# A change to a kernel

A Trainium2 kernel in Tile. Each change is traced through the code before it is run; then its result is given, and at the end why.

## The inputs

From the reference program:

~~~python
D_MODEL = 2048
BATCH = 1
SEQ = 512
DEPTH = 2
HEAD_DIM = 128
N_HEADS_A = D_MODEL // HEAD_DIM
N_KV_A = 4
ROT_DIM = HEAD_DIM // 4
IDX_HEADS = 16
IDX_DIM = 64
IDX_ROT = IDX_DIM // 4
TOPK_MAX = 256
N_HEADS_B = D_MODEL // HEAD_DIM
N_KV_B = 4
BLOCK_Q = 128
PLE_DIM = 256
ROPE_THETA = 500000.0
LN_EPS = 1e-5
N_A_LAYERS = DEPTH // 2
N_B_LAYERS = DEPTH - N_A_LAYERS
ALPHA = (2.0 * DEPTH) ** 0.25
BETA = (8.0 * DEPTH) ** -0.25
WIDTH_A = N_HEADS_A * HEAD_DIM
KVW_A = N_KV_A * HEAD_DIM
SPLITS_A = tuple(int(c) for c in np.cumsum([WIDTH_A, KVW_A, KVW_A, WIDTH_A, IDX_HEADS * IDX_DIM, IDX_DIM]))
COLS_A = WIDTH_A + 2 * KVW_A + WIDTH_A + IDX_HEADS * IDX_DIM + IDX_DIM + IDX_HEADS
WIDTH_B = N_HEADS_B * HEAD_DIM
KVW_B = N_KV_B * HEAD_DIM
kernel_name = "yoco_dsa_stickbreaking_deepnorm_ple"
_drawn_inputs = setup_inputs
def setup_inputs(seed: int = 0) -> dict:
    key = jax.random.key(seed)
    ks = jax.random.split(key, 12)
    nrm = jax.random.normal
    x = nrm(ks[0], (BATCH, SEQ, D_MODEL), jnp.float32)
    p = nrm(ks[1], (DEPTH, BATCH, SEQ, PLE_DIM), jnp.float32)
    positions = jnp.broadcast_to(jnp.arange(SEQ, dtype=jnp.int32)[None, :], (BATCH, SEQ))
    w_in_a = nrm(ks[2], (N_A_LAYERS, D_MODEL, COLS_A), jnp.float32) * D_MODEL ** -0.5
    w_o_a = nrm(ks[3], (N_A_LAYERS, WIDTH_A, D_MODEL), jnp.float32) * (WIDTH_A ** -0.5 * BETA)
    w_kv_b = nrm(ks[4], (D_MODEL, 2 * KVW_B), jnp.float32) * D_MODEL ** -0.5
    w_in_b = nrm(ks[5], (N_B_LAYERS, D_MODEL, 2 * WIDTH_B), jnp.float32) * D_MODEL ** -0.5
    w_o_b = nrm(ks[6], (N_B_LAYERS, WIDTH_B, D_MODEL), jnp.float32) * (WIDTH_B ** -0.5 * BETA)
    ln_g = 1.0 + 0.02 * nrm(ks[7], (DEPTH, D_MODEL), jnp.float32)
    ln_b = 0.02 * nrm(ks[8], (DEPTH, D_MODEL), jnp.float32)
    w_ple = nrm(ks[9], (DEPTH, PLE_DIM, D_MODEL), jnp.float32) * PLE_DIM ** -0.5
    w_ple_gate = nrm(ks[10], (DEPTH, D_MODEL, D_MODEL), jnp.float32) * D_MODEL ** -0.5
    return {"x": x, "p": p, "positions": positions, "w_in_a": w_in_a, "w_o_a": w_o_a,
            "w_kv_b": w_kv_b, "w_in_b": w_in_b, "w_o_b": w_o_b, "ln_g": ln_g, "ln_b": ln_b,
            "w_ple": w_ple, "w_ple_gate": w_ple_gate}
def setup_inputs(seed=0):
    import zlib
    import numpy as np
    out = dict(_drawn_inputs(seed))
    spreads = {}
    factors = {}
    for name, (base, spread) in spreads.items():
        noise = np.random.default_rng([zlib.crc32(name.encode()), seed]).standard_normal(out[name].shape)
        drawn = base * np.exp(spread * noise) if base else spread * noise
        out[name] = __import__('jax').numpy.asarray(drawn.astype(out[name].dtype))
    for name, factor in factors.items():
        out[name] = (out[name] * factor).astype(out[name].dtype)
    return out
~~~

## The kernel

This version passes the check below. Parts that the changes do not touch are left out, as marked.

~~~python
import math
from collections import deque
from contextlib import ExitStack
import concourse.bass as bass
import concourse.tile as tile
from concourse import mybir
from concourse._compat import with_exitstack
from concourse.masks import make_identity
F32 = mybir.dt.float32
F32R = mybir.dt.float32r
I32 = mybir.dt.int32
AF = mybir.ActivationFunctionType
ALU = mybir.AluOpType
PSUM = bass.MemoryType.PSUM
DRAM = bass.MemoryType.DRAM
T = 512
H = T // 2
D = 2048
NK = D // 128
NSEL = 128
# ... lines 21 to 25 left out
C_Q, C_K, C_V, C_G, C_IQ, C_IK = 0, 2048, 2560, 3072, 5120, 6144
# ... lines 27 to 33 left out
for _ in range(3):
# ... lines 35 to 37 left out
def run(gen):
    for _ in gen:
        pass
def steps(gen, n):
    for _ in range(n):
        next(gen, None)
# ... lines 44 to 46 left out
    for i, _ in enumerate(main, 1):
# ... lines 48 to 75 left out
):
# ... lines 77 to 101 left out
    top = ctx.enter_context(tc.tile_pool(name="top", bufs=1))
    ctx.enter_context(tc.tile_pool(name="edge", bufs=1, side="right")).tile([128, 24], F32, name="edge")
    dram = ctx.enter_context(tc.tile_pool(name="dram", bufs=1, space=DRAM))
    psum = ctx.enter_context(tc.tile_pool(name="psum", bufs=1, space=PSUM))
# ... lines 106 to 108 left out
        return psum.tile([128, 512], F32, name=name, tag=f"bank{(i + shift[0]) % 8}")
    def split(hi, lo, src, eng=dve):
# ... lines 111 to 123 left out
    F = [top.tile([128, 4, T], F32, name=f"f{c}") for c in range(4)]
# ... lines 125 to 128 left out
    for _ in range(8):
# ... lines 130 to 132 left out
    units = []
    def add_job(src, c0, n=512, nk=NK, strassen=False):
# ... lines 135 to 149 left out
    def next_raw():
        while sent[0] < len(units) and len(raws) < (6 if homes and sent[0] in kv_units else 2 if sent[0] == 3 else 4 if 5 < sent[0] < 24 else 3):
# ... lines 152 to 157 left out
                raw = top.tile([128, 2, 512], F32, name="raw", tag="raw", bufs=3)
            unit = units[sent[0]]
            if len(unit) == 1:
                _, k, n = unit[0].shape
# ... lines 162 to 166 left out
            else:
                src, a, b, c0, n = unit
# ... lines 169 to 190 left out
    class Ahead:
        def __init__(self, items, n):
            self.items, self.n, self.waiting, self.rest = items, n, deque(), 0
        def prime(self):
            while len(self.waiting) < self.n:
                it = next(self.items, None)
                if it is None:
                    break
                self.waiting.append(it)
            return self
        def __next__(self):
            self.prime()
            if self.rest:
                self.rest -= 1
                return self.waiting.popleft()
            it = next(self.items, None)
            if it is not None:
                self.waiting.append(it)
            return self.waiting.popleft()
    class Fed:
        def __init__(self, ahead):
            self.items, self.waiting = ahead.items, ahead.waiting
# ... lines 213 to 218 left out
        def __next__(self):
            return self.waiting.popleft()
    def weight_parts():
        return tuple(top.tile([128, 512], F32R, name=n, tag=n, bufs=3) for n in ("wh", "wl"))
# ... lines 223 to 239 left out
    def first_items():
        def stream(k2):
# ... lines 242 to 248 left out
            if k2 in (2, 3):
                half = slice(64 * (k2 - 2), 64 * (k2 - 1))
# ... lines 251 to 259 left out
        for k2 in range(NK // 2):
            for c in range(2):
# ... lines 262 to 264 left out
                for a in range(2):
                    wh, wl = weight_parts()
                    if k2 == c == 0:
                        cuts = ((NSEL, T), (0, H), (H, T)) if a == 0 else ((0, T),) * 2
                        for n, (lo, hi) in enumerate(cuts):
                            parts, src = (plain(8 * a), x) if n == 0 else ((wh, wl), raw)
# ... lines 271 to 295 left out
    def gemm_w(items, get, banks, n=512, order=range(NK)):
# ... lines 297 to 336 left out
    def paced(fn, *args):
        was, pinned[0] = pinned[0], True
        fn(*args)
        pinned[0] = was
# ... lines 341 to 346 left out
    def pumped_at(gen, when):
        for i, _ in enumerate(gen):
            if bg and i in when:
                one()
            yield
    def pumped(gen, every=1):
        for i, _ in enumerate(gen):
# ... lines 354 to 359 left out
    def strassen_items(widths, wp, places=None):
        units = [n for n in widths for _ in range(NK // 2)]
# ... lines 362 to 381 left out
                wh = top.tile([128, 512], F32R, name="wh", tag="wh", bufs=3)
# ... lines 383 to 393 left out
    def added_items(src, columns, places, wp, sent_ahead):
# ... lines 395 to 410 left out
        for u in range(n):
# ... lines 412 to 416 left out
            for j in range(2):
                wh = top.tile([128, 512], F32R, name="wh", tag="wh", bufs=3)
# ... lines 419 to 422 left out
                cut = slice(j * 128, (j + 1) * 128)
# ... lines 424 to 428 left out
    def kv_items(room, first, later, third=None):
# ... lines 430 to 434 left out
        def parts(src):
# ... lines 436 to 445 left out
            split(*pair, src)
# ... lines 447 to 451 left out
        for _ in range(2 if third is None else 0):
# ... lines 453 to 455 left out
        for k in range(8):
            raw = next_raw()
            s3 = temp()
            dve.tensor_tensor(s3, raw[:, 0], raw[:, 1], ALU.subtract)
            yield parts(raw[:, 0])
            yield parts(s3)
        def sums():
# ... lines 463 to 466 left out
            dve.tensor_tensor(s2, s1, r0[:, 0], ALU.subtract)
            dve.tensor_tensor(s4, r1[:, 0], s2, ALU.subtract)
# ... lines 469 to 471 left out
        for k in range(8):
            three = ready
            for n, src in enumerate(three):
                if n == 2 and k < 7:
                    ready = sums()
                yield parts(src)
    def gemm_quarters(items, products):
        for k in range(NK // 2):
            for get, outs in products:
                pinned[0] = True
                w = next(items)
                pinned[0] = False
                h, l = get(k)
                for j, out in enumerate(outs):
                    s = slice(j * 128, (j + 1) * 128)
                    mm3(out, (h[:, s], l[:, s]), w, k == 0, k == NK // 2 - 1)
                    yield
    def product_banks(first):
        return [bank((first + i) % 8, f"m{i}").rearrange("p (j t) -> p j t", j=2) for i in range(7)]
    def gemm_s(items, C3, M):
        rows = M[0].shape[1]
        for k in range(NK // 2):
            b11, t1 = ((XH[k][:, s], XL[k][:, s]) for s in (slice(0, H), slice(H, T)))
            if C3[k][0].shape[1] == 4:
                t1 = tuple(part[:, 3] for part in C3[k])
            b21, b22 = ((XH[k + 8][:, s], XL[k + 8][:, s]) for s in (slice(0, H), slice(H, T)))
            t2, t3, t4 = ((C3[k][0][:, i], C3[k][1][:, i]) for i in range(3))
            for j in range(rows):
                pinned[0] = True
                a11, a22, a12, s1, s2, s3, s4 = next(items)
                pinned[0] = False
                terms = ((a11, b11), (a12, b21), (s2, t2), (s3, t3), (s1, t1), (s4, b22), (a22, t4))
                for i, (a, b) in enumerate(terms):
                    first, final = (j == 0, j == 1) if rows == 2 else (i % 2 == 0, i % 2 == 1 or i == 6)
                    mm3(M[i][:, j], a, b, k == 0 and first, k == NK // 2 - 1 and final)
                    yield
    def quarter(x, i, j0=0, rows=2):
        j = j0 + rows * (i % 2 == 0)
        t = H * (i in (1, 2))
        return x[:, j : j + rows, t : t + H]
    def combine_added(M, dst, u):
        m1, m2, m6, m7, m5, m3, m4 = M
        c11, c22, c12, c21 = (dst(i) for i in range(4))
        pinned[0] = True
        act.activation(u, m1, AF.Copy)
        act.activation(c21, m7, AF.Copy)
        act.activation(c22, m5, AF.Copy)
        dve.tensor_tensor(c11, m2, u, ALU.add)
        dve.tensor_tensor(u, m6, u, ALU.subtract)
# ... lines 521 to 531 stand in the diff
        if u is None:
            u = wp.tile([128, 2, H], F32, name="u", tag="u", bufs=1)
        u = u[:, : m1.shape[1]]
        c11, c22, c12, c21 = (dst(i) for i in range(4))
        pinned[0] = True
        act.activation(u, m1, AF.Copy)
        act.activation(c21, m7, AF.Copy)
        act.activation(c22, m5, AF.Copy)
# ... lines 540 to 552 stand in the diff
        u, v, w = (uv[:, n : n + 2] for n in (0, 2, 4))
        z = u if z is None else z
        c11, c22, c12, c21 = (quarter(x, i) for i in range(4))
        pinned[0] = True
        act.activation(u, m1, AF.Copy)
        dve.scalar_tensor_tensor(c11, c11, ALPHA, m2, ALU.mult, ALU.add)
        act.activation(v, m7, AF.Copy)
        dve.tensor_tensor(w, m6, u, ALU.add)
        dve.tensor_tensor(c11, c11, u, ALU.add)
        act.activation(z, m5, AF.Copy)
        dve.scalar_tensor_tensor(c12, c12, ALPHA, m3, ALU.mult, ALU.add)
        dve.scalar_tensor_tensor(c21, c21, ALPHA, m4, ALU.mult, ALU.subtract)
        pinned[0] = False
        return [
            lambda: dve.tensor_tensor(v, v, w, ALU.add),
            lambda: dve.tensor_tensor(w, w, z, ALU.add),
            lambda: dve.tensor_tensor(c21, c21, v, ALU.add),
            lambda: dve.tensor_tensor(v, v, z, ALU.add),
            lambda: dve.tensor_tensor(c12, c12, w, ALU.add),
            lambda: dve.scalar_tensor_tensor(c22, c22, ALPHA, v, ALU.mult, ALU.add),
        ]
    def combine_last(wp, M, dst):
        m1, m2, m6, m7, m5, m3, m4 = M
        u = wp.tile([128, 2, H], F32, name="u", tag="u", bufs=1)
        c11, c22, c12, c21 = (dst(i) for i in range(4))
        pinned[0] = True
        act.activation(u, m1, AF.Copy)
        for out, a, b, op in (
            (c11, m2, u, ALU.add),
            (u, m6, u, ALU.add),
            (c21, m7, u, ALU.add),
            (c22, m5, c21, ALU.add),
            (c12, m5, u, ALU.add),
            (c12, m3, c12, ALU.add),
            (c21, c21, m4, ALU.subtract),
# ... lines 588 to 594 left out
    def stream_sums(k, tf, t1, C3, src=None):
        x0, x1 = src or (fblock(k), fblock(k + 8))
        b21, b22 = x1[:, 0:H], x1[:, H:T]
        def sums():
            dve.tensor_tensor(t1, x0[:, H:T], x0[:, 0:H], ALU.subtract)
            s0, s1, s2 = tf if isinstance(tf, tuple) else (tf[:, i] for i in range(3))
            dve.tensor_tensor(s1, b22, x0[:, H:T], ALU.subtract)
            dve.tensor_tensor(s0, b22, t1, ALU.subtract)
            dve.tensor_tensor(s2, s0, b21, ALU.subtract)
# ... lines 604 to 612 left out
    for k in range(8):
        units.append((xT, k, k + 8, 0, T))
        units.extend((w_in_a, k, k + 8, c, 512) for c in (C_IQ, C_IQ + 512))
# ... lines 616 to 619 left out
    kv_rows = w_in_a[:, C_K : C_K + 1024].rearrange("(k p) (a n) -> k p a n", p=128, a=2)
    for n, k in enumerate((*range(8, NK), *range(8), *PAIRS)):
        kv_units[len(units)] = n
        units.append((kv_rows[k],))
    def add_restored(src, c0, stream):
        for k in (4, 5, 6, None, 7, None, 0, 1, 2, 3):
            if k is None:
                first = 4 * (units[-1][1] == 14)
                units.append((stream.rearrange("(k p) t -> p k t", p=128)[:, first : first + 4, H:T],))
            else:
                units.append((src, 2 * k, 2 * k + 1, c0, 512))
# ... lines 631 to 640 left out
    def add_parts(src, parts, first=0):
        for i, n in enumerate(parts):
            if i >= first:
                add_job(src, sum(parts[:i]), n)
    SEVENS = (1, 2)
    def add_finish(layer, w_o):
        for c in range(3):
            add_job(w_o, c * 512, strassen=c == 0 or c in SEVENS)
        add_parts(w_o, PARTS, 3)
        for c in range(4):
            add_job(w_ple[layer], c * 512, nk=2)
        units.extend((w_ple_gate[layer], 2 * k, 2 * k + 1, BLOCKS[layer][c][0] * 128, 512) for c, k in PAIRED)
        if layer:
            for i in range(2, len(LAST_PARTS)):
                add_job(w_ple_gate[layer], sum(LAST_PARTS[:i]), LAST_PARTS[i], strassen=i < 5)
        else:
# ... lines 657 to 670 stand in the diff
    held = [dram.tile([128, 4, T], F32, name=f"held{i}") for i in range(2)]
    add_restored(w_in_b, D, x2)
    for g in range(1, 4):
        add_job(w_in_b, D + g * 512)
    add_finish(1, w_o_b)
    copies = []
    def restore(raw, k, by):
        hi, lo = XH[k][:, H:T], XL[k][:, H:T]
        if by is act or copies:
# ... lines 680 to 682 left out
        dve.tensor_tensor(lo, raw[:, k % 4], hi.bitcast(F32), ALU.subtract)
    def restored_items(between, by=dve, put=bg.extend):
        for k, n in ((0, 6), (4, 2)):
            yield from plain_items([(512, n)])
# ... lines 687 to 690 left out
        yield from plain_items([(512, 8)])
# ... lines 692 to 714 left out
    turned_keys = [dram.tile([128, 4, 128], F32, name=f"kd{g}") for g in range(4)]
# ... lines 716 to 719 left out
    def turn_blocks(blocks, src):
        out = blocks.rearrange("p b (t i) -> p b t i", t=4)
        dve.transpose(out, src.rearrange("p t (b j) -> p b t j", b=4))
    def returned(held, blocks, rows):
        nc.sync.dma_start(held, blocks)
        for b in range(4):
            yield
            nc.sync.dma_start(rows(b), held.rearrange("(a j) b n -> b j a n", a=4)[b])
# ... lines 728 to 733 left out
    ss = tc.tile_pool
# ... lines 735 to 746 left out
    held_t1 = dram.tile([128, 4, T], F32, name="heldt1")
    waiting = deque()
    held_g = {g: dram.tile([128, 4, T], F32, name=f"heldg{g}") for g in (1, 2)}
    held_q = [dram.tile([128, 4, T], F32, name=f"heldq{g}") for g in range(3)]
    def all_items():
        yield from first_items()
        yield from plain_items([(80, NK), *[(512, NK)] * 3])
    items = Ahead(all_items(), 2)
# ... lines 755 to 769 left out
    late = slice(NSEL, T)
    def index_piece(c, j, rw):
# ... lines 772 to 774 left out
        def turn():
            sw = ip.tile([128, LATE], F32, name="isw", tag="isw", bufs=2)
            dve.stream_shuffle(sw, rw, HALF_SWAP_8)
            dve.tensor_tensor(sw, sw, Si[:, late], ALU.mult)
            dve.tensor_tensor(rw, rw, Ci[:, late], ALU.mult)
            dve.tensor_tensor(rw, rw, sw, ALU.add)
        def stack():
            act.activation(sa[0:64], rw[0:64], AF.Copy)
            act.activation(sb[64:128], rw[64:128], AF.Copy)
            dve.tensor_tensor(sa[64:128], rw[0:64], sa[0:64].bitcast(F32), ALU.subtract)
# ... lines 785 to 815 left out
    gemm = first_pair(two)
    gemm = pumped_at(gemm, (*(46 + 5 * i // 2 for i in range(28)), *range(120, 128, 2)))
# ... lines 818 to 837 left out
    def topk(i):
# ... lines 839 to 844 left out
        def more():
# ... lines 846 to 888 left out
    def queries(g, where):
        banks = [bank(b, "q") for b in where]
        yield from gemm_w(items, plain, banks)
# ... lines 892 to 895 left out
        at = 4 * (g < 2)
# ... lines 897 to 899 left out
    def both():
        yield from queries(0, (4, 5, 6, 7))
        yield from queries(1, (3, 4, 5, 6))
    gemm = pumped_at(both(), (*range(0, 32, 2), *range(34, 104, 3), *range(104, 128, 2)))
# ... lines 904 to 911 left out
    for _ in index_scores():
# ... lines 913 to 917 left out
    sp = pc_.enter_context(ss(name="spa", bufs=1, side="right"))
    u, t3, t4 = (sp.tile([128, 2, T], F32, name=n) for n in ("u", "t3", "t4"))
# ... lines 920 to 926 left out
    run(gemm)
    def pair(first, name):
        return [bank((first + j) % 8, name) for j in range(2)]
    def half(row, t):
        return lambda k: (XH[k + row][:, t : t + H], XL[k + row][:, t : t + H])
    def summed(i):
        return lambda k: tuple(part[:, k] for part in CA[i])
    gemm = pumped(queries(2, (7, 0, 1, 2)), 3)
# ... lines 935 to 941 left out
    temps = [F[3][:, n] for n in range(4)] + [t3[:, n] for n in range(2)]
    kv = Ahead(kv_items([None, sp], temps[:2], temps[4:], temps[2:4]), 6)
    paced(kv.prime)
    run(gemm)
    kv.n = 4
    Kf, Vf = F[1], F[2]
    c11, c12, c21, c22 = Kf[:, 0:2], Kf[:, 2:4], Vf[:, 0:2], Vf[:, 2:4]
    rounds = [bg.pop() for _ in range(len(bg) - 2)][::-1]
    for n, k in zip((0, 1, 2, 3, 5, 6, 8, 9), range(8)):
        bg.insert(n, lambda k=k: split(XH[k][:, H:T], XL[k][:, H:T], T1[1][k]))
    m2, m4 = pair(3, "m2"), pair(5, "m4")
    run(pumped(gemm_quarters(kv, ((half(8, 0), m2), (summed(2), m4))), 2))
    paced(rounds[0])
    for j in range(2):
        paced(act.activation, c11[:, j], m2[j], AF.Copy)
    for j in range(2):
        paced(lambda: act.activation(c21[:, j], m4[j], AF.Copy, scale=-1.0))
    bg.append(rounds[1])
    m1, m7 = pair(1, "m1"), pair(7, "m7")
    run(pumped_at(gemm_quarters(kv, ((half(0, 0), m1), (summed(1), m7))), (0,)))
    for j in range(2):
        paced(act.activation, c22[:, j], m7[j], AF.Copy)
    m6, m5, m3 = pair(3, "m6"), pair(5, "m5"), pair(7, "m3")
    gemm = gemm_quarters(kv, ((summed(0), m6), (half(0, H), m5), (half(8, H), m3)))
    for j in range(2):
        steps(gemm, 8)
        paced(act.activation, u[:, j], m1[j], AF.Copy)
        paced(dve.tensor_tensor, c11[:, j], c11[:, j], m1[j], ALU.add)
    steps(gemm, 42 - 16)
    def rest_items():
        yield from restored_items(lambda: None, act, lambda some: waiting.extendleft(reversed(some)))
        yield from plain_items([(512, NK)])
    two = [flat[0][:, 4 * n : 4 * n + 4].rearrange("p a t -> p (a t)") for n in range(2)]
    pinned[0] = True
    third, fourth = (t.rearrange("p a t -> p (a t)") for t in (t3, t4))
    places = [two[n % 2] for n in range(7)] + [(third, fourth, two[1], two[0])[n % 4] for n in range(14)] + [two[1], third, fourth]
    added = added_items(w_in_a, (C_G + 512, C_G + 1024, C_Q + 1536), places, sp, range(7, 21))
    items = Ahead(added, 2).prime()
    pinned[0] = False
    steps(gemm, 2)
    for j in range(2):
        paced(dve.tensor_tensor, u[:, j], u[:, j], m6[j], ALU.add)
    steps(gemm, 2)
    for j in range(2):
        paced(act.activation, c12[:, j], m5[j], AF.Copy)
# ... lines 987 to 993 stand in the diff
    def key_rows(g, rows=slice(0, 128)):
        return Kf[rows, :, g * 128 : (g + 1) * 128]
    def key_turns(g):
        blocks = sp.tile([128, 4, 128], F32, name="kx", tag="kx", bufs=2)
        paced(turn_blocks, blocks, key_rows(g))
        yield
        yield from returned(
            turned_keys[g], blocks, lambda b: key_rows(g, slice(32 * b, 32 * b + 32)) if b else KP[32 * g : 32 * g + 32]
        )
# ... lines 1003 to 1009 left out
    for n, g in enumerate((1, 2, 3)):
        M = product_banks(1 - n)
        gemm = pumped_at(gemm_s(items, C3A, M), PUMPS[n])
        if n == 1:
            bg.extend(rounds[2:])
            steps(gemm, 6)
            for k in range(4):
                turns = key_turns(k)
                for ahead in (5, 13, 2, 2, 2, 1):
                    next(turns, None)
                    steps(gemm, ahead)
        if n == 2:
            bg.extend(turned_rows(KP, lambda g: key_rows(g, slice(0, 32)), by_place, by_token))
        if n == 2:
            steps(gemm, 84)
            nc.gpsimd.dma_start(F[0][:, 0:2], held_q[0][:, 0:2])
        run(gemm)
        drain()
        if n < 2:
            bg.extend(combine_added(M, lambda i: quarter(F[3], i), u[:, :, 0:H]))
            bg.extend(lambda j=j: act.activation(F[3][:, j], F[3][:, j], AF.Silu) for j in range(4))
            bg.append(lambda g=g: nc.gpsimd.dma_start(held_g[g], F[3]))
# ... lines 1032 to 1038 stand in the diff
    K = [tuple(pkv.tile([128, T], F32R, name=f"k{s}{g}") for s in "hl") for g in range(4)]
    V = [tuple(pkv.tile([128, 512], F32R, name=f"v{s}{t}") for s in "hl") for t in range(4)]
    shift[0] = 6
    def split_query(g, h):
        q = tuple(pkv.tile([128, T], F32R, name=f"q{s}", tag=f"q{s}", bufs=4) for s in "hl")
        split(*q, F[g][:, h])
        return q
    def split_value(t):
        split(*V[t], Vf[:, t])
    def split_key(g):
        split(*(by_token(k) for k in K[g]), key_rows(g).rearrange("p a (t i) -> p a t i", t=4))
    rows = packed_rows()
    turns = turned_rows(rows, lambda h: F[3][0:32, h])
# ... lines 1052 to 1060 left out
    def scores(g, i):
        w = 128 * (i + 1)
        s = slice(i * 128, w)
        sm = pb.tile([128, 4, 4], F32, name="sm", tag="sm", bufs=2)
        P[i] = pb.tile([128, 4, 384 + 128 * (i % 2)], F32, name="p", tag=f"p{i % 2}")
        for h in range(4):
# ... lines 1067 to 1079 left out
            if (g, i, h) == (0, 3, 3):
                waiting.extend((*late, pack_rows, *[lambda: None] * 3, *turns))
# ... lines 1082 to 1086 left out
    class Apply:
        def __init__(self, g, i):
            self.g, self.i, self.made, self.used, self.ready = g, i, 0, 0, deque()
# ... lines 1090 to 1098 left out
        def values(self):
            d = slice(self.g * 128, (self.g + 1) * 128)
            kb = self.used
            mm3(self.po, [v[:, d] for v in V[kb]], self.ready.popleft(), kb == 0, kb == self.i)
# ... lines 1103 to 1108 left out
    gate_tiles = deque((rows, swapped[-1], Cq, Sq))
# ... lines 1110 to 1113 left out
    def one_waiting():
        with tc.issue_after(newest["exp"].ins), tc.issue_after(newest["soft"].ins):
            waiting.popleft()()
# ... lines 1117 to 1128 left out
    def filling():
        for g in (0, 3):
            banks = mm_banks("g")
            yield from gemm_w(items, plain, banks, order=range(NK) if g else (*range(8, NK), *range(8)))
            gated(g, banks)
    fill = filling()
    def beside(order, following, values):
        for c in order.replace(" ", ""):
# ... lines 1137 to 1140 left out
            elif c == "S":
                next(following)
# ... lines 1143 to 1155 left out
        (1, 1): "S T f S T S f V S f V ff",
        (1, 2): "S T f S T f V S f T V S f V ffff",
        (1, 3): "fffff S T f S T f V S T f V S T f V ff V f",
        (3, 2): "S T f S T f V S T f V S f V fffff",
        (3, 3): "T ff T f V T f V T f V f V",
    }
    for g in (2, 3):
        OTHERS[g, 0] = "S T S f S f V S fff"
        OTHERS[g, 1] = "S T f S T S f V S f V ff"
    def first_query(h):
        Q[0, h] = split_query(0, h)
    for ahead, fn, n in (
        (1, lambda _: late.popleft()(), 0), (1, lambda _: late.popleft()(), 0), (1, split_key, 0),
        (2, first_query, 0), (2, first_query, 1), (2, split_value, 0), (1, split_value, 1), (1, first_query, 2),
        (1, split_key, 1), (1, first_query, 3),
    ):
        steps(fill, ahead)
        paced(fn, n)
    waiting.extend((
        *[lambda: None] * 2, lambda: split_key(2), lambda: split_key(3),
        lambda: nc.gpsimd.dma_start(F[1], held_q[1]), *[lambda: None] * 2, lambda: split_value(2), lambda: None,
        lambda: split_value(3), lambda: nc.gpsimd.dma_start(F[2], held_q[2]),
    ))
    first = scores(0, 0)
    beside("S f S f S f S fff", first, None)
    run(first)
    for g in range(4):
        for i in range(4):
# ... lines 1184 to 1186 left out
            run(following)
# ... lines 1188 to 1193 left out
    run(fill)
# ... lines 1195 to 1201 left out
    def finish_layer(layer, resid, last, keep, early, ahead):
        def chunk_rows(src, c):
            return src[c * 512 : (c + 1) * 512, :].rearrange("(j p) t -> p j t", p=128)
# ... lines 1205 to 1211 left out
        def parts_of(src):
            parts = tuple(lp.tile([128, T], F32R, name=n, tag=n, bufs=2) for n in ("th", "tl"))
            split(*parts, src)
# ... lines 1215 to 1232 left out
        def centre_block(n, by):
            dve.tensor_tensor(fblock(n), fblock(n), by, ALU.subtract)
        def centred_residual(n):
            y = fblock(n)
            dve.scalar_tensor_tensor(y, y, ALPHA, cen, ALU.mult, ALU.subtract)
        def onto(n, b):
            dve.tensor_tensor(fblock(n), fblock(n), b, ALU.add)
# ... lines 1240 to 1244 left out
        def outer_sums(k):
            x0, x1 = fblock(k), fblock(k + 8)
            dve.tensor_tensor(uv[:, 3], x0[:, H:T], x0[:, 0:H], ALU.subtract)
            dve.tensor_tensor(uv[:, 1], x1[:, H:T], x0[:, H:T], ALU.subtract)
        def inner_sums(k):
            x1 = fblock(k + 8)
            dve.tensor_tensor(uv[:, 0], x1[:, H:T], uv[:, 3], ALU.subtract)
            dve.tensor_tensor(uv[:, 2], uv[:, 0], x1[:, 0:H], ALU.subtract)
# ... lines 1253 to 1260 left out
        gemm = gemm_w(wo, plain, banks, order=PAIRS)
# ... lines 1262 to 1264 left out
        def lows(k):
            for n in (k, k + 8):
                dve.tensor_tensor(XL[n], fblock(n), XH[n].bitcast(F32), ALU.subtract)
        def high_sums(k):
            act.activation(four[k][0], uv[:, 0:4], AF.Copy)
        def low_sums(k):
            dve.tensor_tensor(four[k][1], uv[:, 0:4], four[k][0].bitcast(F32), ALU.subtract)
# ... lines 1272 to 1296 left out
        for c in SEVENS:
            M = product_banks(3 - c)
# ... lines 1299 to 1313 left out
            late = combine_onto(uv, M, F[c], F[2][:, 2].rearrange("p (j t) -> p j t", j=2) if c == 1 else None)
# ... lines 1315 to 1323 left out
        E8 = [
            kept.enter_context(tc.tile_pool(name=f"e{i}{layer}", bufs=1, side="right")).tile([128, 4, T], F32, name=f"E{i}")
# ... lines 1326 to 1360 left out
        gemm = pumped_at(gemm_w(wo, plain, banks, 256), often)
# ... lines 1362 to 1429 left out
        def last_gate(gitems, gemm, two):
# ... lines 1431 to 1473 left out
            M = product_banks(6)
# ... lines 1475 to 1477 left out
            late = combine(None, M, left.__getitem__, some().rearrange("p (j t) -> p j t", j=2))
# ... lines 1479 to 1481 left out
            M = [four[i // 2][:, i % 2 : i % 2 + 1] for i in range(7)]
# ... lines 1483 to 1526 left out
        gemm = gemm_two(gitems, plain, two)
# ... lines 1528 to 1541 left out
        with tc.tile_pool(name=f"pe{layer}", bufs=1, side="right") as ep:
# ... lines 1543 to 1579 left out
    shared = []
    def first_sums(E8):
        shared.extend(E8)
        for k in (4, 3):
            C3.extend(c3_tiles(pc_.enter_context(tc.tile_pool(name=f"pc{k}", bufs=1)), k))
# ... lines 1585 to 1588 left out
    def half_build(n, first):
        t = slice(first, first + H)
# ... lines 1591 to 1593 left out
    def first_blocks(gemm):
# ... lines 1595 to 1606 left out
        run(gemm)
# ... lines 1608 to 1611 left out
    def gate_items():
        yield from restored_items(lambda: bg.append(lambda: split_keys(1)))
        yield from plain_items([(512, NK)] * 3)
    C3.extend(c3_tiles(pc_.enter_context(tc.tile_pool(name="pc1", bufs=1)), 1))
    V, K = ([tuple(spots[n : n + 2]) for n in where] for where in ((0, 2, 4, 6), (8, 14) * 2))
    Q, A = ([tuple(spots[n : n + 2]) for n in where] for where in ((18, 12, 16, 10), (20, 22)))
    def split_keys(g):
        src = Kf[:, :, g * 128 : (g + 1) * 128].rearrange("p a (t i) -> p a t i", t=4)
        split(*(by_token(k) for k in K[g]), src)
    def split_values(t):
        split(*V[t], Vf[:, t])
    def split_scaled(g, i):
        if g < 2:
            qh, ql = Q[i]
            src = F[g][:, i]
        else:
            qh, ql = (q.rearrange("p (h q) -> p h q", h=4) for q in Q[i])
            src = F[g][:, :, i * 128 : (i + 1) * 128]
        act.activation(qh, src, AF.Copy, scale=HSCALE)
        dve.scalar_tensor_tensor(ql, src, HSCALE, qh.bitcast(F32), ALU.mult, ALU.subtract)
    with tc.tile_pool(name="sp", bufs=1) as sp:
        Kf, Vf = shared
        def pair(first, name):
            return [bank((first + j) % 8, name) for j in range(2)]
        def half(row, t):
            return lambda k: (XH[k + row][:, t : t + H], XL[k + row][:, t : t + H])
        def summed(i):
            return lambda k: (C3[k][0][:, i], C3[k][1][:, i])
        c11, c12, c21, c22 = Kf[:, 0:2], Kf[:, 2:4], Vf[:, 0:2], Vf[:, 2:4]
        u, t3 = F[3][:, 2:4], F[1][:, 0:2]
        def beside(gemm, pieces):
# ... lines 1643 to 1647 left out
            run(gemm)
        sp.tile([128, 2, H], F32, name="u", tag="u", bufs=1)
        kv_room.append(sp)
        items = kitems
        items.n, items.rest = 6, 2
        paced(items.prime)
        items.n = 4
# ... lines 1655 to 1661 left out
        m2, m4 = pair(5, "m2"), pair(7, "m4")
        beside(
            gemm_quarters(items, ((half(8, 0), m2), (summed(2), m4))),
# ... lines 1665 to 1675 left out
        for j in range(2):
            paced(act.activation, c11[:, j], m2[j], AF.Copy)
        for j in range(2):
            paced(lambda: act.activation(c21[:, j], m4[j], AF.Copy, scale=-1.0))
        m1, m7 = pair(1, "m1"), pair(3, "m7")
        beside(
            gemm_quarters(items, ((half(0, 0), m1), (summed(1), m7))),
            {0: (lower(7, H),)},
        )
        for j in range(2):
            paced(act.activation, u[:, j], m1[j], AF.Copy)
            paced(dve.tensor_tensor, c11[:, j], c11[:, j], m1[j], ALU.add)
        for j in range(2):
            paced(act.activation, c22[:, j], m7[j], AF.Copy)
        m6, m5, m3 = pair(5, "m6"), pair(7, "m5"), pair(1, "m3")
        gemm = gemm_quarters(items, ((summed(0), m6), (half(0, H), m5), (half(8, H), m3)))
        def third_pass(gemm, following, u, t3, c12, m6, m5, m3):
            steps(gemm, 42)
            pinned[0] = True
            following.prime()
            pinned[0] = False
            steps(gemm, 2)
            for j in range(2):
                paced(dve.tensor_tensor, u[:, j], u[:, j], m6[j], ALU.add)
            steps(gemm, 2)
            for j in range(2):
                paced(act.activation, c12[:, j], m5[j], AF.Copy)
            run(gemm)
# ... lines 1704 to 1727 stand in the diff
        for j in range(2):
            paced(act.activation, c22[:, j], m7[j], AF.Copy)
        m6, m5, m3 = pair(3, "m6"), pair(5, "m5"), pair(7, "m3")
        gemm = gemm_quarters(items, ((summed(0), m6), (half(0, H), m5), (half(8, H), m3)))
# ... lines 1732 to 1759 stand in the diff
                items = Ahead(gate_items(), 2).prime()
                combined = combine_last(sp, M, lambda i: quarter(dst, i))
            else:
                bg.extend(combine(sp, M, lambda i: quarter(dst, i)))
                bg.extend(lambda t=t: split_values(t) for t in range(4))
                bg.append(lambda: split_keys(0))
                bg.extend(lambda i=i: split_scaled(0, i) for i in (3, 1, 2))
    pv_.close()
    px = pc_.enter_context(ss(name="px", bufs=1))
    def gate_first(banks):
        for kb in (*range(8, NK), *range(8)):
            wh, wl = next(items)
            for j, out in enumerate(banks):
                s = slice(j * 128, (j + 1) * 128)
# ... lines 1774 to 1786 left out
    class Sticks:
        units = [(3, 3), (1, 1), (3, 2), (1, 0), (3, 1), (2, 2), (3, 0), (2, 1), (0, 0), (2, 0)]
# ... lines 1789 to 1793 left out
        def diagonal(self, u):
            return u < 10 and self.units[u][0] == self.units[u][1]
        def totals(self, kb):
            return slice(96, 128) if kb % 2 else slice(0, 1)
        def logits(self, u):
            i, kb = self.units[u]
            z = self.state[u] = bank(4 + u % 2 if u else 7, "z")
            ks = slice(kb * 128, (kb + 1) * 128)
# ... lines 1802 to 1816 left out
        def plus(self, u):
            z, e = self.state[u]
            sp = work()
            dve.scalar_tensor_tensor(sp, z, 0.0, e, ALU.max, ALU.add)
            self.state[u] = z, sp
        def high(self, u):
            i, kb = self.units[u]
            z, sp = self.state[u]
            if kb < i:
                total = self.total.pop(i)
                if kb % 2:
                    dve.tensor_tensor(sp[0:1], sp[0:1], total[0:1], ALU.add)
                else:
                    rows = slice(96, 128)
                    dve.scalar_tensor_tensor(sp[rows], total[rows], ident[rows, 127:128], sp[rows], ALU.mult, ALU.add)
            hi = px.tile([128, 512], F32R, name="sh", tag="sh", bufs=2)
            dve.tensor_copy(hi, sp)
# ... lines 1834 to 1837 left out
            self.state[u] = z, sp, hi
        def low(self, u):
            z, sp, hi = self.state[u]
            lo = px.tile([128, 512], F32R, name="sl", tag="sl", bufs=2)
            dve.tensor_tensor(lo, sp, hi.bitcast(F32), ALU.subtract)
            self.state[u] = z, hi, lo
        def weights(self, u):
            i, kb = self.units[u]
# ... lines 1846 to 1850 left out
            if kb:
                rows = self.totals(kb)
                total = self.total[i] = self.total.pop((i, kb))
                dve.tensor_tensor(total[rows], total[rows], z[rows], ALU.subtract)
# ... lines 1855 to 1859 left out
        def values(self, u):
            i, kb = self.units[u]
# ... lines 1862 to 1869 left out
        def leave(self, u):
            i, kb = self.units[u]
# ... lines 1872 to 1879 left out
        def turn(self, s, gaps):
            late = self.diagonal(s)
# ... lines 1882 to 1930 left out
        for _ in range(min(n, len(bg))):
# ... lines 1932 to 1944 left out
    items = Fed(items)
    gemm = gate_first(banks)
# ... lines 1947 to 1949 left out
        for _ in range(n):
# ... lines 1951 to 2036 left out
~~~

## The check

Each version is built for the chip and then run in the instruction-level simulator with its race detector on. The run must end, and the outputs must be finite and agree with the reference within bounds. A version can fail by a data race, a semaphore race, a deadlock, NaN or inf, wrong values, a read of memory that it has not written, or a refusal by the build. The simulator fills memory that was never written with NaN and refuses most reads of bytes that still belong to an earlier tile. Tile gives a tile its slot at its first write; tiles of one tag take their slots in the order in which the code first writes them, while other ready work may be reordered; a deadlock over slots is found when the kernel is built.

## Change 1, to the kernel above

~~~diff
--- before.py
+++ after.py
@@ -521,11 +521,10 @@
         pinned[0] = False
         paced(dve.tensor_tensor, c12, m3, c22, ALU.subtract)
         return [
-            lambda: dve.tensor_tensor(c22, c22, c21, ALU.subtract),
-            lambda: dve.tensor_tensor(c21, c21, m4, ALU.add),
+            lambda: dve.tensor_tensor(c21, u, c21, ALU.subtract),
+            lambda: dve.tensor_tensor(c22, c22, c21, ALU.add),
+            lambda: dve.tensor_tensor(c21, c21, m4, ALU.subtract),
             lambda: dve.tensor_tensor(c12, c12, u, ALU.subtract),
-            lambda: dve.tensor_tensor(c21, u, c21, ALU.subtract),
-            lambda: dve.tensor_tensor(c22, c22, u, ALU.add),
         ]
     def combine(wp, M, dst, u=None):
         m1, m2, m6, m7, m5, m3, m4 = M
@@ -540,13 +539,12 @@
         dve.tensor_tensor(c11, m2, u, ALU.add)
         dve.tensor_tensor(u, m6, u, ALU.add)
         pinned[0] = False
-        def onto(c):
-            dve.tensor_tensor(c, c, u, ALU.add)
         paced(dve.tensor_tensor, c12, m3, c22, ALU.add)
         return [
+            lambda: dve.tensor_tensor(c21, c21, u, ALU.add),
             lambda: dve.tensor_tensor(c22, c22, c21, ALU.add),
             lambda: dve.tensor_tensor(c21, c21, m4, ALU.subtract),
-            *(lambda c=c: onto(c) for c in (c12, c21, c22)),
+            lambda: dve.tensor_tensor(c12, c12, u, ALU.add),
         ]
     def combine_onto(uv, M, x, z=None):
         m1, m2, m6, m7, m5, m3, m4 = M
@@ -657,14 +655,14 @@
             for i in (2, 3, 4):
                 add_job(w_ple_gate[layer], (BLOCKS[layer][i][0] * 128,), PARTS[i], strassen=i == 4)
     add_finish(0, w_o_a)
-    kv_rows = w_kv_b.rearrange("(k p) (a n) -> k p a n", p=128, a=2)
+    query_rows = w_in_b[:, :1024].rearrange("(k p) (a n) -> k p a n", p=128, a=2)
     for n, k in enumerate((*range(8, NK), *range(8), *PAIRS)):
         kv_units[len(units)] = n
-        units.append((kv_rows[k],))
-    query_rows = w_in_b[:, :1024].rearrange("(k p) (a n) -> k p a n", p=128, a=2)
+        units.append((query_rows[k],))
+    kv_rows = w_kv_b.rearrange("(k p) (a n) -> k p a n", p=128, a=2)
     for n, k in enumerate((*range(8, NK), *range(8), *PAIRS), 32):
         kv_units[len(units)] = n
-        units.append((query_rows[k],))
+        units.append((kv_rows[k],))
     for g in (2, 3):
         add_job(w_in_b, g * 512, strassen=True)
     x2 = dram.tile([D, T], F32, name="x2")
@@ -987,7 +985,7 @@
     run(gemm)
     for j in range(2):
         paced(act.activation, t3[:, j], m3[j], AF.Copy)
-    for out, more in ((c21, c22), (c22, c12), (c12, t3), (c12, u), (c21, u), (c22, u)):
+    for out, more in ((c22, u), (c21, c22), (c22, c12), (c12, t3), (c12, u)):
         bg.append(lambda out=out, more=more: dve.tensor_tensor(out, out, more, ALU.add))
     homes.clear()
     KP = packed_rows()
@@ -1032,7 +1030,7 @@
     nc.gpsimd.dma_start(F[0][:, 2:4], held_q[0][:, 2:4])
     items = Ahead(rest_items(), 2).prime()
     spare_u = pq.tile([128, T], F32, name="wk", tag="wk", bufs=1).rearrange("p (j t) -> p j t", j=2)
-    late = deque(combine_added(M, lambda i: quarter(F[3], i), spare_u))
+    late = deque((*combine_added(M, lambda i: quarter(F[3], i), spare_u), lambda: None))
     pc_.close()
     pkv_ = ExitStack()
     pkv = pkv_.enter_context(ss(name="pkv", bufs=1, side="right"))
@@ -1704,24 +1702,40 @@
             for j in range(2):
                 paced(act.activation, t3[:, j], m3[j], AF.Copy)
         def last_sums(u, t3, c12, c21, c22):
-            for out, more in ((c21, c22), (c22, c12), (c12, t3), (c12, u), (c21, u), (c22, u)):
+            for out, more in ((c22, u), (c21, c22), (c22, c12), (c12, t3), (c12, u)):
                 bg.append(lambda out=out, more=more: dve.tensor_tensor(out, out, more, ALU.add))
-        query_items = Ahead(kv_items([None, sp], [F[0][:, n] for n in (2, 3)], []), 4)
+        kv = Ahead(kv_items([None, sp], [F[0][:, n] for n in (2, 3)], []), 4)
         homes[2] = F[3][:, 0:2]
-        third_pass(gemm, query_items, u, t3, c12, m6, m5, m3)
+        third_pass(gemm, kv, u, t3, c12, m6, m5, m3)
         last_sums(u, t3, c12, c21, c22)
-        items = query_items
+        items = kv
+        turned_queries = [dram.tile([4, 128, 4, 128], F32, name=f"qd{g}") for g in range(2)]
+        def query_turn(g, t):
+            blocks = sp.tile([128, 4, 128], F32, name="qx", tag="qx", bufs=2)
+            paced(turn_blocks, blocks, shared[g][:, t].rearrange("p (a n) -> p a n", a=4))
+            nc.sync.dma_start(turned_queries[g][t], blocks)
+        def query_back(g, b):
+            src = turned_queries[g].rearrange("t (a j) b n -> b j t a n", a=4)[b]
+            nc.sync.dma_start(F[g][32 * b : 32 * b + 32].rearrange("p t (a n) -> p t a n", a=4), src)
         c11, c12, c21, c22 = F[0][:, 0:2], F[0][:, 2:4], F[1][:, 0:2], F[1][:, 2:4]
         t3 = F[2][:, 0:2]
         m2, m4 = pair(3, "m2"), pair(5, "m4")
-        run(pumped_at(gemm_quarters(items, ((half(8, 0), m2), (summed(2), m4))), range(4, 32, 4)))
+        gemm = pumped_at(gemm_quarters(items, ((half(8, 0), m2), (summed(2), m4))), range(3, 27, 5))
+        for t in range(2):
+            steps(gemm, 10)
+            query_turn(0, t)
+        run(gemm)
         drain()
         for j in range(2):
             paced(act.activation, c11[:, j], m2[j], AF.Copy)
         for j in range(2):
             paced(lambda: act.activation(c21[:, j], m4[j], AF.Copy, scale=-1.0))
         m1, m7 = pair(7, "m1"), pair(1, "m7")
-        run(gemm_quarters(items, ((half(0, 0), m1), (summed(1), m7))))
+        gemm = gemm_quarters(items, ((half(0, 0), m1), (summed(1), m7)))
+        for g, t in ((0, 2), (0, 3), (1, 0), (1, 1), (1, 2), (1, 3)):
+            steps(gemm, 5)
+            query_turn(g, t)
+        run(gemm)
         for j in range(2):
             paced(act.activation, u[:, j], m1[j], AF.Copy)
             paced(dve.tensor_tensor, c11[:, j], c11[:, j], m1[j], ALU.add)
@@ -1732,28 +1746,32 @@
         items = strassen_stream([512] * 2, sp)
         third_pass(gemm, items, u, t3, c12, m6, m5, m3)
         last_sums(u, t3, c12, c21, c22)
-        turned_queries = [dram.tile([128, 4, 128], F32, name=f"qd{h}") for h in range(8)]
-        def turns_of(held, n, place):
-            blocks = F[3][:, n % 2].rearrange("p (b n) -> p b n", b=4)
-            paced(turn_blocks, blocks, place(slice(0, 128)))
+        def key_turns(g):
+            s = slice(g * 128, (g + 1) * 128)
+            blocks = F[3][:, g % 2].rearrange("p (b n) -> p b n", b=4)
+            paced(turn_blocks, blocks, F[0][:, :, s])
             yield
-            yield from returned(held, blocks, lambda b: place(slice(32 * b, 32 * b + 32)))
-        def key_place(g):
-            return lambda rows: Kf[rows, :, g * 128 : (g + 1) * 128]
-        def query_place(g, t):
-            return lambda rows: F[g][rows, t].rearrange("p (a n) -> p a n", a=4)
-        queries_of = [[(turned_queries[4 * g + t], t, query_place(g, t)) for t in range(4)] for g in range(2)]
-        keys_of = [(turned_keys[g], g, key_place(g)) for g in range(4)]
+            yield from returned(turned_keys[g], blocks, lambda b: Kf[32 * b : 32 * b + 32, :, s])
+        Vf = F[1]
         for n in (2, 3):
             dst = F[n]
             M = product_banks(3 - n)
             gemm = pumped_at(gemm_s(items, C3, M), (13, 20, 27, 34, 41, 53, 65, 77, 89, 101, 104, 107, 110))
-            steps(gemm, 4)
-            for unit in (*keys_of, *queries_of[0]) if n == 2 else queries_of[1]:
-                turns = turns_of(*unit)
-                for ahead in (4, 4, 1, 1, 1, 2):
-                    next(turns, None)
-                    steps(gemm, ahead)
+            if n == 2:
+                steps(gemm, 44)
+                for g in range(4):
+                    turns = key_turns(g)
+                    for ahead in (4, 9, 0, 0, 0, 2):
+                        next(turns, None)
+                        steps(gemm, ahead)
+                for b in range(4):
+                    query_back(0, b)
+                    steps(gemm, 1)
+            else:
+                steps(gemm, 104)
+                for b in range(4):
+                    query_back(1, b)
+                    steps(gemm, 1)
             run(gemm)
             drain()
             if n == 3:
~~~

### Trace

1. Hunks in order.
- `combine_added`: its returned list goes from five closures to four; the closure reading PSUM `m4` moves from second to third.
- `combine`: five closures become four; `m4` again goes from second to third.
- Units: `query_rows` now takes `kv_units` 0..31 and `kv_rows` takes 32..63.
- Layer A `bg` sums: six become five, reordered.
- `late`: a deque of the four closures plus `lambda: None`.
- `last_sums`: reordered the same way. The second product is now K/V, in `F[0]`, `F[1]`. New `query_turn`, `query_back`, tag `qx` (bufs=2, in `sp`) and DRAM tiles `qd0`, `qd1` of [4,128,4,128].
- Turn loop: `key_turns(g)` goes from `F[0]` to `Kf`, `Vf = F[1]`, and `query_back` is called in both trips.

2. Algebra of `combine_added`. On entry u = m6-m1, c21 = m7, c22 = m5, c12 = m3-m5. Old: c22 = m5-m7+u, c21 = u-m7-m4, c12 = m3-m5-u. New: c21 = u-m7, then c22 = m5+u-m7, then c21 = u-m7-m4, then c12 = m3-m5-u. The results are equal.

3. Algebra of `combine`. On entry u = m6+m1 and c12 = m3+m5. Old: c22 = m5+m7+u, c21 = m7-m4+u, c12 = m3+m5+u. New: c21 = m7+u, c22 = m5+m7+u, c21 -= m4, c12 += u. Equal. The `late = combine(None, ...)` consumer is left out.

4. Algebra of the five sums. On entry c22 = m7, c21 = -m4, c12 = m5, t3 = m3. New: c22 = m7+u; c21 = -m4+m7+u; c22 = m7+u+m5; c12 = m5+m3+u. These match the old six.

5. Units. Both views are "(k p) (a n) -> k p a n" over 1024 columns, since 2*KVW_B = 1024, and each loop has 32 entries. The first product now holds the queries in `shared`, and the second holds K in `F[0]` and V in `F[1]`. The consumers must follow that swap; steps 6 to 8 check them.

6. Query turn. Pumps are at 3, 8, 13, 18, 23: five, for five sums. Is `shared[0][:, 0]` final after 10 steps? t=0 and t=1 lie in c11, completed by `paced(dve.tensor_tensor, c11[:, j], c11[:, j], m1[j], ALU.add)` earlier. t=2 onward come after `drain()`. Layout: the turn gives blocks[32a+j, b, 32h+i] = src[32a+i, h, 32b+j]. `query_back` sends (b, j, t, a, n) to `F[g][32b+j, t, a*128+n]`, the same place as the removed `query_place` path. Each element is named once. Closed.

7. Key turn. With n == 2, sums pump at 13, 20, 27, 34, 41, and `steps(gemm, 44)` has passed all five, so `F[0]` is final. Each `key_turns` takes 4+9+2 = 15 steps, four take 60, reaching 104 of 112. `query_back(0, b)` overwrites `F[0]` only after the four reads. `Kf` = `shared[0]` was read by `query_turn(0, *)` earlier. Every writer precedes its reader in program order.

8. Values. For n == 3 `bg` holds 4 combine closures, 4 `split_values`, 1 `split_keys`, 3 `split_scaled`. Pumps at 13, 20, 27, 34 take the combine; 41, 53, 65, 77 take `split_values`. `query_back(1, b)` comes after 104 steps, so `F[1]` as V is already split. `split_scaled(0, 3)` at 101 reads `F[0]`, returned in the previous trip. Closed on printed lines; the memory behind `spots` is left out.

9. `qx` adds 2 x 2048 bytes per partition to `sp`. The pool total cannot be formed.

10. PSUM life of `m4` in layer A for n < 2. n=0 uses `product_banks(1)`, banks 1..7, so `m4` is bank 7; n=1 uses banks 0..6, and its `m4` is bank 6; n=2 uses 7, 0..5. Bank 7 is read in `bg` during trip n=1 and `drain()` follows before n=2 is written. Bank 6 is unused by n=2. Moving the read by one pump is harmless there.

11. The last trip, n = 2, is different. M is `product_banks(-1)`: m1=7, m2=0, m6=1, m7=2, m5=3, m3=4, m4=5, and bank 6 is idle. The eager part of `combine_added` reads everything except `m4`. Then `shift[0] = 6`: logical 0..7 become physical 6, 7, 0, 1, 2, 3, 4, 5 (taking the earlier shift as 0, which this order fits). So `m4` sits in logical bank 7.

12. When is `m4` read? The opening schedule has two entries `(1, lambda _: late.popleft()(), 0)`. Old second entry: `c21 += m4`, so bank 5 was released after two steps of `fill`. New first two: `c21 = u - c21` and `c22 += c21`. The `m4` read is third and stays in the deque. The added `lambda: None` restores the count of five but not that position.

13. What takes the remainder? Only `waiting.extend((*late, pack_rows, ...))`, under `if (g, i, h) == (0, 3, 3)`. Before that come all scores of (0,0), (0,1), (0,2), most of (0,3), transposes and values for earlier blocks, and the `fill` gemm with its four banks. `waiting` closures are also issued by `one_waiting`, under `tc.issue_after(newest["exp"].ins)` and `tc.issue_after(newest["soft"].ins)`.

14. Does something in between need logical bank 7? Bank tags have one buffer (`psum` is `bufs=1`), so the next tile of tag `bank5` cannot be written before `m4` is released, which needs the read of step 12. The fill takes four banks; scores, transposes and `po` share the other four. The exact numbers are left out. If any of them takes logical 7, its first write waits on the `m4` read.

15. Could that read simply be scheduled early? Its data are ready, but `issue_after` ties it, if `soft` is a VectorE instruction, behind the newest softmax instruction of block (0,2) or (0,3). That instruction depends on score, transpose or value tiles queued behind the blocked bank. The chain closes: bank 5 tile -> `m4` release -> VectorE read -> softmax instruction -> scores -> bank 5 tile. That is a cycle over slots, found when the kernel is built.

16. Weighing. The algebra, the query/KV swap, the turns and the value split all close. The one open fault is the `m4` read pushed out of the two early pops into closures emitted after (0,3,3), while its bank is one of only eight. It is not certain because the bank numbers of scores, transposes and `po` are left out, but four fill banks plus the attention tiles leave little room for an idle bank. The forecast is a deadlock over the PSUM slot; next would be a space refusal from `qx`.

Verdict before the run: it deadlocks (chance of passing: 30 in 100).

### Result

The version deadlocked.

~~~text
DeadlockException: Deadlock detected!
Tile o_4841 (needed by I-4891, InstMatmult from kernel.py::114) is waiting for a slot of tag 'bank5' of pool 'psum' (bufs=1); all of that tag's slots are held by m6_4135.
Tile raw_4915 (needed by I-4916, InstDMACopy from kernel.py::185) is waiting for a slot of tag 'raw' (without tag= or offset=, a tile's tag is its name) of pool 'top' (bufs=3); all of that tag's slots are held by raw_4818, raw_4820, raw_4913.
Tile wh_4917 (needed by I-4919, InstActivation from kernel.py::93) is waiting for a slot of tag 'wh' (without tag= or offset=, a tile's tag is its name) of pool 'top' (bufs=3); all of that tag's slots are held by wh_4762, wh_4822, wh_4882.
If the tiles on a line above must be live at the same time, raise bufs= for their tag or give some of them another tag.
  line 2051, in kernel: with tile.TileContext(nc, schedule_with_timeline_sim=True) as tc:
~~~

## Trying a fix

Steps 11 to 15 found it: `m6_4135` is the last trip's `m4` in `bank5`, and `o_4841` waits for its release. The third closure reads it, so a repair needs three pops within the opening schedule's first two fill steps.

~~~diff
--- before.py
+++ after.py
@@ -1031,5 +1031,5 @@
     items = Ahead(rest_items(), 2).prime()
     spare_u = pq.tile([128, T], F32, name="wk", tag="wk", bufs=1).rearrange("p (j t) -> p j t", j=2)
-    late = deque((*combine_added(M, lambda i: quarter(F[3], i), spare_u), lambda: None))
+    late = deque((*combine_added(M, lambda i: quarter(F[3], i), spare_u), *[lambda: None] * 2))
     pc_.close()
     pkv_ = ExitStack()
@@ -1164,5 +1164,6 @@
         Q[0, h] = split_query(0, h)
     for ahead, fn, n in (
-        (1, lambda _: late.popleft()(), 0), (1, lambda _: late.popleft()(), 0), (1, split_key, 0),
+        (1, lambda _: late.popleft()(), 0), (0, lambda _: late.popleft()(), 0),
+        (1, lambda _: late.popleft()(), 0), (1, split_key, 0),
         (2, first_query, 0), (2, first_query, 1), (2, split_value, 0), (1, split_value, 1), (1, first_query, 2),
         (1, split_key, 1), (1, first_query, 3),
~~~

The third pop now reads `m4` after two fill steps, where the old second pop read it, so `bank5` is released before attention starts. Six entries less three pops leave three for `waiting`, as before the change. The remaining risks are `qx` taking 4096 bytes per partition in `sp`, and the left-out consumer of `combine(None, ...)`, whose `m4` read also moved from second to third. Passing is somewhat more likely than failing. Chance of passing: 66 in 100.

The patched version passed the check.

The run confirms that an `m4` read after two fill steps releases the slot, and that `sp` holds the two `qx` tiles; the patched version was not run on a chip. The patch cures the fault and gives up no part of the change; no run tested the added filler alone. "so a repair needs three pops" is too strong: popping the first closure before the schedule would also make the `m4` read the second pop.

## Why change 1 failed

The rule comes from the message and the code: a slot of a `bufs=1` tag is reused only once its holder is released, so the last read of a PSUM tile must not have to wait for work that needs the next tile of that bank. Before the change, `dve.tensor_tensor(c21, c21, m4, ALU.add)` stood second in the returned list, and the second pop issued it after two fill steps.

On a chip. The build stops while the instructions are being ordered, so no program exists and nothing reaches a chip.

The trace in hindsight. Steps 11 to 13 decided it, and they hold. Step 14 was a guess, since the attention bank numbers are left out; the message settles that the bank was wanted again. Step 15's chain through the softmax rests on left-out lines, as does which block's softmax it names, and the message does not print that part. The space doubt about `qx` in steps 9 and 16 is settled: the patched version keeps those tiles and builds. It also keeps the reordered sums and the query and K/V swap of steps 2 to 8, so their values pass.

To carry over. When a list of deferred closures is reordered or shortened, find which closure makes the last read of each PSUM tile and count the pops that run before the next tile of that bank is written. A read that the code writes later is safe only if it can still be scheduled without waiting for work that needs that next tile, so check what orders it, such as `tc.issue_after`; filler that restores the list's length does not restore that position.
